# Low halves of the gate-projection weights (phases GA and GB) formed by an accumulating DMA instead of a Vector subtraction

A Trainium2 kernel in raw Bass, reviewed for correctness before it was run.

## The reference

~~~python
import jax, jax.numpy as jnp
from jax import lax
import numpy as np
D_MODEL = 1024
BATCH = 1
SEQ = 512
DEPTH = 2
DEC_BATCH = 8
DEC_SEQ = 8
PAST_LEN = 4096
PAGE_SIZE = 128
N_META = 16
RET_HEADS = 4
RET_DK = 256
RET_DV = 512
RET_QK = RET_HEADS * RET_DK
RET_V = RET_HEADS * RET_DV
CHUNK = 128
ROPE_BASE = 10000.0
LRU_WIDTH = 1536
LRU_BLOCKS = 16
LRU_BLOCK = LRU_WIDTH // LRU_BLOCKS
CONV_W = 4
LRU_C = 8.0
EPS = 1e-6
SPLIT_IDX = (RET_QK,
             2 * RET_QK,
             2 * RET_QK + RET_V,
             2 * RET_QK + 2 * RET_V,
             2 * RET_QK + 2 * RET_V + LRU_WIDTH,
             2 * RET_QK + 2 * RET_V + 2 * LRU_WIDTH,
             2 * RET_QK + 2 * RET_V + 2 * LRU_WIDTH + D_MODEL)
IN_COLS = 2 * RET_QK + 2 * RET_V + 2 * LRU_WIDTH + 2 * D_MODEL
kernel_name = "hybrid_retention_rglru_meta_step"
def rmsnorm(x, g):
    xf = x.astype(jnp.float32)
    y = xf * lax.rsqrt(jnp.mean(xf * xf, axis=-1, keepdims=True) + EPS)
    return (y * g.astype(jnp.float32)).astype(x.dtype)
def rope(x, pos):
    half = x.shape[-1] // 2
    inv = ROPE_BASE ** (-jnp.arange(half, dtype=jnp.float32) / half)
    ang = pos.astype(jnp.float32)[:, None] * inv[None, :]
    cos = jnp.cos(ang)[None, :, None, :]
    sin = jnp.sin(ang)[None, :, None, :]
    xf = x.astype(jnp.float32)
    x1, x2 = xf[..., :half], xf[..., half:]
    return jnp.concatenate([x1 * cos - x2 * sin, x2 * cos + x1 * sin], axis=-1)
def retention_log_gamma():
    return jnp.log1p(-(2.0 ** (-5.0 - jnp.arange(RET_HEADS, dtype=jnp.float32))))
def retention_chunk(q, k, v, S, log_g):
    L = q.shape[1]
    idx = jnp.arange(L, dtype=jnp.float32)
    diff = idx[:, None] - idx[None, :]
    decay = jnp.where((diff >= 0)[None], jnp.exp(log_g[:, None, None] * jnp.maximum(diff, 0.0)[None]), 0.0)
    scores = jnp.einsum('blhd,bmhd->bhlm', q, k) * decay[None]
    inner = jnp.einsum('bhlm,bmhe->blhe', scores, v)
    cross_decay = jnp.exp(log_g[None, :] * (idx[:, None] + 1.0))
    cross = jnp.einsum('blhd,bhde->blhe', q, S) * cross_decay[None, :, :, None]
    state_decay = jnp.exp(log_g[None, :] * (L - 1.0 - idx)[:, None])
    S_new = jnp.exp(log_g * L)[None, :, None, None] * S + jnp.einsum(
        'blhd,blhe->bhde', k * state_decay[None, :, :, None], v)
    return inner + cross, S_new
def retention_prompt(q, k, v, log_g):
    B = q.shape[0]
    S0 = jnp.zeros((B, RET_HEADS, RET_DK, RET_DV), jnp.float32)
    o_meta, S = retention_chunk(q[:, :N_META], k[:, :N_META], v[:, :N_META], S0, log_g)
    def to_chunks(t):
        t = t[:, N_META:]
        n = t.shape[1] // CHUNK
        return t.reshape((B, n, CHUNK) + t.shape[2:]).swapaxes(0, 1)
    def body(S_c, qkv):
        qc, kc, vc = qkv
        o, S_n = retention_chunk(qc, kc, vc, S_c, log_g)
        return S_n, o
    S, o = lax.scan(body, S, (to_chunks(q), to_chunks(k), to_chunks(v)))
    o = o.swapaxes(0, 1).reshape(B, -1, RET_HEADS, RET_DV)
    return jnp.concatenate([o_meta, o], axis=1), S
def group_norm(o, g):
    mu = jnp.mean(o, axis=-1, keepdims=True)
    var = jnp.mean(jnp.square(o - mu), axis=-1, keepdims=True)
    y = (o - mu) * lax.rsqrt(var + EPS)
    B, L = o.shape[0], o.shape[1]
    return y.reshape(B, L, RET_V) * g.astype(jnp.float32)
def causal_conv(xb, buf, w, b):
    L = xb.shape[1]
    xp = jnp.concatenate([buf.astype(xb.dtype), xb], axis=1)
    y = b + sum(xp[:, j:j + L] * w[j] for j in range(CONV_W))
    return y, xp[:, -(CONV_W - 1):]
def rglru(xc, h0, w_r, b_r, w_i, b_i, lam):
    B, L, W = xc.shape
    xf = xc.astype(jnp.float32)
    xblk = xf.reshape(B, L, LRU_BLOCKS, LRU_BLOCK)
    r = jax.nn.sigmoid(jnp.einsum('blnc,ncd->blnd', xblk, w_r.astype(jnp.float32)).reshape(B, L, W) + b_r.astype(jnp.float32))
    i = jax.nn.sigmoid(jnp.einsum('blnc,ncd->blnd', xblk, w_i.astype(jnp.float32)).reshape(B, L, W) + b_i.astype(jnp.float32))
    log_a = -LRU_C * r * jax.nn.softplus(-lam.astype(jnp.float32))
    a = jnp.exp(log_a)
    bterm = jnp.sqrt(-jnp.expm1(2.0 * log_a)) * (i * xf)
    bterm = bterm.at[:, 0].add(a[:, 0] * h0.astype(jnp.float32))
    def comb(left, right):
        a1, b1 = left
        a2, b2 = right
        return a1 * a2, a2 * b1 + b2
    _, h = lax.associative_scan(comb, (a, bterm), axis=1)
    return h, h[:, -1]
def mixer_layer(x, pos, S0, conv_buf, h0, is_prompt, ln_g, w_in, cw, cb, w_r, b_r, w_i, b_i, lam, gn_g, w_a, w_b, w_o):
    B, L, _ = x.shape
    xn = rmsnorm(x, ln_g)
    proj = xn @ w_in
    q, k, v, z_a, x_b, z_b, g_a, g_b = jnp.split(proj, SPLIT_IDX, axis=-1)
    q = rope(q.reshape(B, L, RET_HEADS, RET_DK), pos)
    k = rope(k.reshape(B, L, RET_HEADS, RET_DK), pos) * (RET_DK ** -0.5)
    v = v.reshape(B, L, RET_HEADS, RET_DV).astype(jnp.float32)
    log_g = retention_log_gamma()
    if is_prompt:
        ret, S_new = retention_prompt(q, k, v, log_g)
    else:
        ret, S_new = retention_chunk(q, k, v, S0.astype(jnp.float32), log_g)
    o_a = group_norm(ret, gn_g).astype(x.dtype) * jax.nn.silu(z_a)
    xc, conv_new = causal_conv(x_b, conv_buf, cw, cb)
    h, h_last = rglru(xc, h0, w_r, b_r, w_i, b_i, lam)
    o_b = h.astype(x.dtype) * jax.nn.silu(z_b)
    merged = jax.nn.sigmoid(g_a) * (o_a @ w_a) + jax.nn.sigmoid(g_b) * (o_b @ w_b)
    return x + merged @ w_o, S_new, conv_new, h_last
def setup_inputs(seed: int = 0) -> dict:
    key = jax.random.key(seed)
    ks = jax.random.split(key, 24)
    f32 = jnp.float32
    a0 = jax.random.uniform(ks[12], (DEPTH, LRU_WIDTH), f32, 0.9, 0.999)
    return {
        "x_prompt": jax.random.normal(ks[0], (BATCH, SEQ, D_MODEL), f32),
        "x_sample": jax.random.normal(ks[1], (DEC_BATCH, DEC_SEQ, D_MODEL), f32),
        "state_ret": 0.3 * jax.random.normal(ks[2], (DEPTH, DEC_BATCH, RET_HEADS, RET_DK, RET_DV), f32),
        "state_conv": jax.random.normal(ks[3], (DEPTH, DEC_BATCH, CONV_W - 1, LRU_WIDTH), f32),
        "state_rglru": 0.5 * jax.random.normal(ks[4], (DEPTH, DEC_BATCH, LRU_WIDTH), f32),
        "meta_tokens": jax.random.normal(ks[5], (N_META, D_MODEL), f32),
        "ln_gain": 1.0 + 0.02 * jax.random.normal(ks[6], (DEPTH, D_MODEL), f32),
        "w_in": jax.random.normal(ks[7], (DEPTH, D_MODEL, IN_COLS), f32) * D_MODEL ** -0.5,
        "conv_w": jax.random.normal(ks[8], (DEPTH, CONV_W, LRU_WIDTH), f32) * CONV_W ** -0.5,
        "conv_b": 0.01 * jax.random.normal(ks[9], (DEPTH, LRU_WIDTH), f32),
        "w_r": jax.random.normal(ks[10], (DEPTH, LRU_BLOCKS, LRU_BLOCK, LRU_BLOCK), f32) * LRU_BLOCK ** -0.5,
        "b_r": 0.01 * jax.random.normal(ks[11], (DEPTH, LRU_WIDTH), f32),
        "w_i": jax.random.normal(ks[13], (DEPTH, LRU_BLOCKS, LRU_BLOCK, LRU_BLOCK), f32) * LRU_BLOCK ** -0.5,
        "b_i": 0.01 * jax.random.normal(ks[14], (DEPTH, LRU_WIDTH), f32),
        "lru_lambda": jnp.log(a0) - jnp.log1p(-a0),
        "gn_gain": 1.0 + 0.02 * jax.random.normal(ks[15], (DEPTH, RET_V), f32),
        "w_a": jax.random.normal(ks[16], (DEPTH, RET_V, D_MODEL), f32) * RET_V ** -0.5,
        "w_b": jax.random.normal(ks[17], (DEPTH, LRU_WIDTH, D_MODEL), f32) * LRU_WIDTH ** -0.5,
        "w_o": jax.random.normal(ks[18], (DEPTH, D_MODEL, D_MODEL), f32) * D_MODEL ** -0.5,
        "final_gain": 1.0 + 0.02 * jax.random.normal(ks[19], (D_MODEL,), f32),
    }
def reference(x_prompt, x_sample, state_ret, state_conv, state_rglru, meta_tokens, ln_gain, w_in, conv_w, conv_b,
              w_r, b_r, w_i, b_i, lru_lambda, gn_gain, w_a, w_b, w_o, final_gain):
    B = x_prompt.shape[0]
    meta = jnp.broadcast_to(meta_tokens.astype(x_prompt.dtype)[None], (B, N_META, D_MODEL))
    xp = jnp.concatenate([meta, x_prompt], axis=1)
    pos_p = jnp.arange(xp.shape[1], dtype=jnp.int32)
    xs = x_sample
    pos_s = PAST_LEN + jnp.arange(xs.shape[1], dtype=jnp.int32)
    ret_p, conv_p, h_p, ret_s, conv_s, h_s = [], [], [], [], [], []
    for l in range(DEPTH):
        params = (ln_gain[l], w_in[l], conv_w[l], conv_b[l], w_r[l], b_r[l], w_i[l], b_i[l], lru_lambda[l],
                  gn_gain[l], w_a[l], w_b[l], w_o[l])
        xp, S_pl, c_pl, h_pl = mixer_layer(
            xp, pos_p, None, jnp.zeros((B, CONV_W - 1, LRU_WIDTH), xp.dtype),
            jnp.zeros((B, LRU_WIDTH), jnp.float32), True, *params)
        xs, S_sl, c_sl, h_sl = mixer_layer(
            xs, pos_s, state_ret[l], state_conv[l], state_rglru[l], False, *params)
        ret_p.append(S_pl); conv_p.append(c_pl); h_p.append(h_pl)
        ret_s.append(S_sl); conv_s.append(c_sl); h_s.append(h_sl)
    y_prompt = rmsnorm(xp, final_gain)[:, N_META:]
    y_sample = rmsnorm(xs, final_gain)
    return (y_prompt, y_sample,
            jnp.stack(ret_p), jnp.stack(conv_p), jnp.stack(h_p),
            jnp.stack(ret_s), jnp.stack(conv_s), jnp.stack(h_s))
_drawn_inputs = setup_inputs
def setup_inputs(seed=0):
    import zlib
    import numpy as np
    out = dict(_drawn_inputs(seed))
    spreads = {}
    factors = {'b_r': 23.056, 'b_i': 8.0, 'gn_gain': 6.314, 'final_gain': 8.029}
    for name, (base, spread) in spreads.items():
        noise = np.random.default_rng([zlib.crc32(name.encode()), seed]).standard_normal(out[name].shape)
        drawn = base * np.exp(spread * noise) if base else spread * noise
        out[name] = __import__('jax').numpy.asarray(drawn.astype(out[name].dtype))
    for name, factor in factors.items():
        out[name] = (out[name] * factor).astype(out[name].dtype)
    return out
~~~

## The kernel before

This version passed the check below.

Parts that the change does not touch are left out, as marked.

~~~python
import concourse.bass as bass
from concourse import mybir
from contextlib import ExitStack
import numpy as np
D_MODEL, DEPTH, SEQ, N_META = 1024, 2, 512, 16
DEC_BATCH, DEC_SEQ, PAST_LEN = 8, 8, 4096
HEADS, DK, DV = 4, 256, 512
LRU, LRU_BLOCK, CONV_W, LRU_C = 1536, 96, 4, 8.0
EPS, ROPE_BASE = 1e-6, 10000.0
P = 128
TP = N_META + SEQ
TS = DEC_BATCH * DEC_SEQ
T = TP + TS
HALF = T // 2
HALVES = ((0, HALF), (HALF, T))
KT = D_MODEL // P
LT = LRU // P
GROUPS = 4
TB = 5
TAIL = T - 4 * P
TAILP = TP - 4 * P
BLK = [P, P, P, P, TAIL]
RING = 4
AHEAD = 3
S_RING = 4
PAIRS = ((0, 0), (0, 1), (1, 0), (1, 1), (1, 2), (2, 1), (2, 2))
GATE_ROWS = (((0, 0, 96),), ((0, 96, 128), (1, 0, 64)), ((1, 64, 128), (2, 0, 32)), ((2, 0, 128),))
GATE_RECTS = ((1, 0, 96, 128, 96, 128), (1, 2, 96, 128, 0, 64), (1, 1, 0, 64, 96, 128), (1, 3, 0, 64, 0, 64),
              (2, 3, 64, 128, 64, 128), (2, 5, 64, 128, 0, 32), (2, 4, 0, 32, 64, 128), (2, 6, 0, 32, 0, 32),
              (0, 0, 0, 128, 0, 128), (3, 6, 0, 128, 0, 128))
SCORE_JOBS = (((0, 0, 256, 0),), ((1, 0, P, 0), (2, 0, P, P)), ((3, 0, P, 0), (4, 0, TAIL, P)))
INNER = (((0, 0),), ((0, P), (1, 2 * P)), ((2, 3 * P),), ((3, 4 * P),))
STAGES = ((0, 1), (2,), (3,))
LATE = 2 * P
KEY_BLOCKS = ((0, 1), (2, 3), (4,))
STACK = 4
QUAD = 32
PAIRED = 2
GROWS = 4
GREW = 2 * PAIRED + 2 * STACK
ORDER = (0, 2, 5, 7, 1, 3, 4, 6)
RAW = 4
VALUE_ORDER = (4, 0, 1, 2, 3)
LOADS = ((0, 1), (1, 2), (2, 4), (4, 6), (6, 8))
WARM = 10
# ... lines 46 to 54 left out
PARTS = len(pieces(0))
SC_TAIL = 5 * P
SC_W = SC_TAIL + P
ROWS = 32
XPAD = TP + 3 + DEC_BATCH * (DEC_SEQ + 3)
C_COS, C_SIN = 0, T
C_D4 = 2 * T
C_KD = C_D4 + HEADS * TAIL
C_GQ = C_KD + HEADS * TB
C_G8 = C_GQ + HEADS * DEC_SEQ
C_ID = C_G8 + HEADS
C_W = C_ID + P
L_LN, L_GN = 0, KT
L_CW = L_GN + HEADS * 4
L_CB = L_CW + LT * CONV_W
L_BR = L_CB + LT
L_BI = L_BR + LT
L_LAM = L_BI + LT
L_CST = L_LAM + LT
L_H0 = L_CST + LT * DEC_BATCH * 3
L_W = L_H0 + LT * DEC_BATCH
SEQS = 1 + DEC_BATCH
def constants():
# ... lines 78 to 81 left out
    pos = np.concatenate([np.arange(TP), np.tile(PAST_LEN + np.arange(DEC_SEQ), DEC_BATCH)]).astype(np.float32)
# ... lines 83 to 106 left out
class Phase:
    def __init__(self, before, passes, units, jobs):
        ring = [name for name, _ in jobs if name[0] != "apart"]
        self.passes, self.units, self.count = passes, units, len(ring)
# ... lines 111 to 120 left out
        self.full = full
        assert done == units and len(ring) % RING == 0 and units % RING == 0
        self.after = (self.job0 + passes * len(ring), self.unit0 + passes * units, self.full0 + passes * full)
def halves(name, ends):
    return [((name, 0), 0), ((name, 1), ends)]
def phases():
    r = []
    for t in range(4):
        r += halves(("proj", t), 1)
    r += [(("apart", u), 1) for u in range(3)] + [(("v", j), j // 3) for j in range(4)]
    for t in range(8, 11):
        slot = [(("grown", t - 8, i), 0) for i in range(2)]
# ... lines 133 to 138 left out
        if t == 9:
            r += [(("score", n), 0) for n in range(len(SCORE_JOBS))]
    r += [(("inner", j), 0) for j in range(4)] + [((("proj", 10), 1), 1)]
    r += [(("oT", c), 0) for c in range(4)] + [((("proj", 11), 0), 0), (("oT", 4), 0), ((("proj", 11), 1), 1)]
# ... lines 143 to 145 left out
    for g in range(2):
        def apart(which):
            return [(("apart", g, which, gate, n), 0) for gate in range(2) for n in range(2)]
        for t in range(5):
            l += halves(("proj", g, t), 1)
        l += apart(0) + halves(("proj", g, 5), 1) + apart(1)
        for gate in range(2):
            l += halves(("gate", g, 3, gate), 0)
        l += apart(2)
    four = [x for t in range(4) for x in halves(("proj", t), 1)]
    b = []
# ... lines 157 to 159 left out
    at = (0, 0, 0)
    for name, passes, units, jobs in (("R", HEADS, 16, r), ("L", 2, 12, l), ("GA", 2, 4, four), ("GB", 2, 4, four),
                                      ("B", 1, 12, b), ("O", 2, 4, four)):
        out[name] = Phase(at, passes, units, jobs)
        at = out[name].after
    return out, at
PH, (JOBS_LAYER, UNITS_LAYER, FULL_LAYER) = phases()
UNITS = DEPTH * UNITS_LAYER
def trunk(nc, x_in, w_units, gate_w, packs, final_gain, consts, decay, state_ret,
          y_out, ret_p, ret_s, conv_out, h_out):
    f32, f32r = mybir.dt.float32, mybir.dt.float32r
    ALU, ACT = mybir.AluOpType, mybir.ActivationFunctionType
    MUL, ADD, SUB = ALU.mult, ALU.add, ALU.subtract
    ds = bass.ds
    ctx = ExitStack()
    with ctx:
# ... lines 176 to 182 left out
        xn_hi, xn_lo = keep("xn_hi", [P, KT, T], f32r), keep("xn_lo", [P, KT, T], f32r)
        w_hi = keep("w_hi", [P, RING, 1024], f32r)
        top[0] = (top[0] + 31) // 32 * 32
        w_raw = alias("w_raw", top[0], [P, RING, 1024])
        w_lo = keep("w_lo", [P, RING, 1024], f32r)
        acc = keep("acc", [P, KT, T])
        cst = keep("cst", [P, C_W])
# ... lines 190 to 211 left out
        R = place([("qk", [P, 4, T], f32), ("qk_hi", [P, 4, T], f32r), ("vo", [P, TB * 512], f32),
# ... lines 213 to 260 left out
        Nr = place([("sq", [P, 2, T], f32), ("sqs", [P, KT // 2, T], f32)], region)
        sq, sqs = (Nr[n][1] for n in ("sq", "sqs"))
        assert region + (2 + KT // 2) * T * 4 <= R["vo"][0]
        Xr = place([("xg_hi", [P, KT, T], f32r), ("xg_lo", [P, KT, T], f32r)], R["vo"][0])
        xg_hi, xg_lo = Xr["xg_hi"][1], Xr["xg_lo"][1]
        assert Xr["xg_lo"][0] + KT * T * 4 <= min(R["kst"][0], Mr["xT"][0])
        trig = alias("trig", R["sc"][0], [P, 2, T])
        rstd = alias("rstd", nc.sbuf_usable_end // 32 * 32 - T * 4, [P, T])
        assert R["S"][0] + S_RING * 2 * DV * 4 <= nc.sbuf_usable_end // 32 * 32 - T * 4
        assert 2 * T <= 2 * SC_W
        xnf = alias("xnf", R["zz"][0] + 2 * T * 4, [P, 2, T])
        rot_k = alias("rot_k", R["kst"][0], [P, 2, T])
        assert R["kst"][0] + 2 * T * 4 <= R["kst3"][0]
        yT = alias("yT", Lr["xpad"][0], [P, KT, T])
        cos, sin = cst[:, C_COS:C_COS + T], cst[:, C_SIN:C_SIN + T]
        ident = cst[:, C_ID:C_ID + P]
        x_scr = nc.dram_tensor("x_scr", [DEPTH - 1, P, KT * T], f32, kind="Internal").ap()
        k_scr = nc.dram_tensor("k_scr", [TAIL // 8, STACK, 8, DK], f32, kind="Internal").ap()
        v_scr = nc.dram_tensor("v_scr", [TAIL // 8, STACK, 8, DV], f32, kind="Internal").ap()
        pair = [ctx.enter_context(nc.psum_tensor(f"bank{i}", [P, 2 * 512], f32)) for i in range(RING // 2)]
        pair += [ctx.enter_context(nc.psum_tensor(n, [P, 2 * 512], f32)) for n in ("sums", "last")]
        bank = [pair[i // 2][:, i % 2 * 512:i % 2 * 512 + 512] for i in range(RING)]
        sums = [pair[2][:, 0:512], pair[2][:, 512:1024]]
        v_last, o_last = pair[3][:, 0:512], pair[3][:, 512:1024]
        grown = sums + [v_last, o_last]
        def first_grown(c, i):
            return grown[i] if i < PAIRED else psum_of("R", ("grown", c, i - PAIRED))
        kt_bank = [sums[0], sums[1], sums[0]]
        def sem(name):
            return ctx.enter_context(nc.semaphore(name))
        unit_in = [sem(f"unit_in{i}") for i in range(RING)]
        unit_hi, unit_lo, unit_done = sem("unit_hi"), sem("unit_lo"), sem("unit_done")
        psum_full = sem("psum_full")
        bank_free = [sem(f"bank_free{i}") for i in range(RING)]
        const_in, trig_in, ones_ready, x_ready, x_stored, x_again = (sem(n) for n in (
            "const_in", "trig_in", "ones_ready", "x_ready", "x_stored", "x_again"))
        gain_in = sem("gain_in")
        xgh_ready, xg_ready = sem("xgh_ready"), sem("xg_ready")
        x_init = [sem(f"x_init{i}") for i in range(len(LOADS))]
        first_in, first_hi_ready, first_lo_ready, eps_ready = (sem(n) for n in (
            "first_in", "first_hi_ready", "first_lo_ready", "eps_ready"))
        sq_ready, sqs_ready, sum_ready, std_ready, xnf_ready, xnh_ready, xn_ready = (sem(n) for n in (
            "sq_ready", "sqs_ready", "sum_ready", "std_ready", "xnf_ready", "xnh_ready", "xn_ready"))
        lam_ready, lamexp_ready, par_ready = sem("lam_ready"), sem("lamexp_ready"), sem("par_ready")
        oapl_ready = sem("oapl_ready")
        qz_clear = sem("qz_clear")
        lp_in, dec_in, qk_ready = sem("lp_in"), sem("dec_in"), sem("qk_ready")
        qkh_ready, qkl_ready, kt_full, kt_free, kt_ready, kth_ready = (sem(n) for n in (
            "qkh_ready", "qkl_ready", "kt_full", "kt_free", "kt_ready", "kth_ready"))
        vth_ready, scm_ready, sch_ready, zero_ready, rest_ready, scr_in, st_in = (sem(n) for n in (
            "vth_ready", "scm_ready", "sch_ready", "zero_ready", "rest_ready", "scr_in", "st_in"))
        vscr_in = sem("vscr_in")
        v_tail_full, v_tail_ready = sem("v_tail_full"), sem("v_tail_ready")
        zt_ready, ktok_ready, vtok_ready, sc_ready = (sem(n) for n in (
            "zt_ready", "ktok_ready", "vtok_ready", "sc_ready"))
        oraw_ready, o_last_full, var_ready, rsd_ready, on_ready = (sem(n) for n in (
            "oraw_ready", "o_last_full", "var_ready", "rsd_ready", "on_ready"))
        s_in = [sem(f"s_in{i}") for i in range(S_RING)]
        s_out = [sem(f"s_out{i}") for i in range(S_RING)]
        s_upd, sp_ready, sp_out = sem("s_upd"), sem("sp_ready"), sem("sp_out")
        spx_hi, spx_lo, tail_full, state_full = sem("spx_hi"), sem("spx_lo"), sem("tail_full"), sem("state_full")
        grown_full, grown_free = sem("grown_full"), sem("grown_free")
        oa_ready, oah_ready, oal_ready, r_done, ret_stored = (sem(n) for n in (
            "oa_ready", "oah_ready", "oal_ready", "r_done", "ret_stored"))
        gwh_ready, gwl_ready, xch_ready, xcl_ready = (sem(n) for n in (
            "gwh_ready", "gwl_ready", "xch_ready", "xcl_ready"))
        gw_free, gw_in = sem("gw_free"), [sem("gw_in0"), sem("gw_in1")]
        xb_ready, xc_ready, zlt_ready, i_ready, at_ready, sqrt_ready, ob_ready = (sem(n) for n in (
            "xb_ready", "xc_ready", "zlt_ready", "i_ready", "at_ready", "sqrt_ready", "ob_ready"))
        gate_free, mix_in = sem("gate_free"), [sem("mix_in0"), sem("mix_in1")]
        lru_left = sem("lru_left")
        lru_out, obh_ready, obl_ready = sem("lru_out"), sem("obh_ready"), sem("obl_ready")
        ga_ready, ga_used, gb_ready = sem("ga_ready"), sem("ga_used"), sem("gb_ready")
        mg_ready, mgh_ready, mgl_ready = sem("mg_ready"), sem("mgh_ready"), sem("mgl_ready")
        yg_ready, y_ready, y_stored, passed = sem("yg_ready"), sem("y_ready"), sem("y_stored"), sem("passed")
        def wait_job(eng, ph, l, it, name):
            p = PH[ph]
            if p.ends[name]:
                eng.wait_ge(unit_done, l * UNITS_LAYER + it * p.units + (p.unit0 + p.nth[name]))
            else:
                eng.wait_ge(psum_full, l * FULL_LAYER + it * p.full + (p.full0 + p.nth[name]))
        def apart(eng):
            eng.sem_inc(passed, 1)
        def psum_of(ph, name):
            return bank[PH[ph].index[name] % RING]
        def freed(ph, name):
            return bank_free[PH[ph].index[name] % RING]
        def wait_bank(eng, ph, l, it, name):
            p = PH[ph]
            n = p.index[name]
            eng.wait_ge(bank_free[n % RING], l * (JOBS_LAYER // RING) + it * (p.count // RING)
                        + ((p.job0 + n) // RING + 1))
        GROUP = [4] + [KT] * DEPTH
        NORM_AT = {1: (0, 1), 2: (2, 3), 3: (4, 5), 4: (6,), 5: (7,)}
        def buffer(n, k):
            return k % 2
        def added(n, k):
            each = [sum(1 for j in range(KT) if j % g) for g in GROUP]
            return sum(each[:n]) + sum(1 for j in range(k + 1) if j % GROUP[n])
        def is_value(u):
            at = u % UNITS_LAYER
            return at < HEADS * 16 and 4 <= at % 16 < 8
        def arrived(u):
            return 16 * sum(2 if is_value(n) else 1 for n in range(u % RING, u + 1, RING))
        def v_bank(j):
            return psum_of("R", ("v", j)) if j < 4 else v_last
        def split_hi(act, ph, l, it, i):
            p = PH[ph]
            n = i + AHEAD
            if l * UNITS_LAYER + it * p.units + p.unit0 + n >= UNITS:
                return
            act.wait_ge(unit_in[n % RING], arrived(l * UNITS_LAYER + it * p.units + p.unit0 + n))
            act.activation(w_hi[:, n % RING, :], w_raw[:, n % RING, :], ACT.Copy).then_inc(unit_hi, 1)
        def split_lo(dve, ph, l, it, i):
            p = PH[ph]
            n = i + AHEAD
            if l * UNITS_LAYER + it * p.units + p.unit0 + n >= UNITS:
                return
            dve.wait_ge(unit_hi, l * UNITS_LAYER + it * p.units + (p.unit0 + n + 1))
            dve.tensor_tensor(w_lo[:, n % RING, :], w_raw[:, n % RING, :], w_hi[:, n % RING, :].bitcast(f32),
                              SUB).then_inc(unit_lo, 1)
        block = ctx.enter_context(nc.Block())
        @block.sync
        def _(sp):
            def load_x(n):
                a, b = LOADS[n]
                sp.dma_start(acc[:, a:b, :].rearrange("p k t -> p (k t)"), x_in[:, a * T:b * T])\
                    .then_inc(x_init[n], 16)
            def load_unit(i):
                sp.dma_start(w_raw[:, i, :], w_units[i]).then_inc(unit_in[i], 16)
            load_x(0)
            sp.dma_start(w_raw[:, 0, 0:4 * P], w_units[0][:, 0:4 * P]).then_inc(first_in, 16)
            load_x(1)
            load_x(2)
            sp.dma_start(w_raw[:, 0, 4 * P:8 * P], w_units[0][:, 4 * P:8 * P]).then_inc(unit_in[0], 16)
            load_x(3)
            load_unit(1)
            load_x(4)
            sp.dma_start(cst[:, 0:C_D4], consts[:, 0:C_D4]).then_inc(trig_in, 16)
            load_unit(2)
            sp.dma_start(cst[:, C_D4:C_W], consts[:, C_D4:C_W]).then_inc(const_in, 16)
            load_unit(3)
            sp.dma_start(fgain[:, :], final_gain).then_inc(const_in, 16)
            sp.wait_ge(zero_ready, 1)
            sp.dma_start(k_scr[:, 3], kst3[0:TAIL, :].bitcast(f32)).then_inc(scr_in, 16)
            for n in range(2):
                sp.dma_start(v_scr[:, 3, :, n * DK:n * DK + DK], kst3[0:TAIL, :].bitcast(f32)).then_inc(vscr_in, 16)
            def key_rows(hh):
                sp.wait_ge(ktok_ready, hh + 1)
                if hh:
                    sp.wait_ge(st_in, hh * 64)
                for n, src in enumerate((ktok_hi, ktok_lo, ktok_hi)):
                    sp.dma_start(k_scr[:, n], src[0:TAIL, 4, :].bitcast(f32)).then_inc(scr_in, 16)
            def key_stack(hh):
# ... lines 415 to 431 left out
            def stacked(scr):
                return scr[2:10].rearrange("(g q) p r e -> (q p r) g e", g=2)
            for u in range(RING, UNITS):
                l, at = u // UNITS_LAYER, u % UNITS_LAYER
                sp.wait_ge(unit_done, u + 1 - RING)
                if is_value(u):
                    n = at % 16 - 4
                    for i in range(2):
                        k = 2 * n + i
                        sp.dma_start(w_raw[:, u % RING, i * DV:i * DV + DV].rearrange("p (c w) -> p c w", c=4),
                                     w_units[u - n:u - n + 4, :, k * P:k * P + P].rearrange("c p w -> p c w"))\
                            .then_inc(unit_in[u % RING], 16)
                else:
                    sp.dma_start(w_raw[:, u % RING, :], w_units[u]).then_inc(unit_in[u % RING], 16)
                if at < HEADS * 16:
                    hh = l * HEADS + at // 16
# ... lines 448 to 460 left out
        def _(pool):
            pool.memset(eps[:, :], EPS)
            pool.memset(minus_half[:, 0:TB], -0.5)
            pool.drain().then_inc(eps_ready, 1)
            pool.wait_ge(x_init[len(LOADS) - 1], 16)
            pool.dma_start(lp[:, KT:L_W], packs[0][:, KT:L_W]).then_inc(lp_in, 16)
            pool.dma_start(dec[:, :], decay[0]).then_inc(dec_in, 16)
# ... lines 468 to 471 left out
            for l in range(0, DEPTH):
# ... lines 473 to 479 left out
                for h in range(0, HEADS):
                    hh = l * HEADS + h
                    def uses(slot):
                        return len(range(slot, DEC_BATCH, S_RING))
                    def load_state(n):
                        s, b = n % S_RING, ORDER[n]
# ... lines 486 to 493 left out
                    if h == 0:
                        for k in range(KT):
                            pool.wait_ge(xnh_ready, l * KT + k + 1)
                            apart(pool)
                            pool.tensor_tensor(xn_lo[:, k, :], xnf[:, k % 2, :], xn_hi[:, k, :].bitcast(f32), SUB)\
                                .then_inc(xn_ready, 1)
# ... lines 500 to 503 left out
                    for pair in range(S_RING // PAIRED):
                        pool.wait_ge(s_upd, hh * (DEC_BATCH // PAIRED) + (pair + 1))
                        apart(pool)
                        for n in range(pair * PAIRED, pair * PAIRED + PAIRED):
                            store_state(n)
                        for n in range(pair * PAIRED, pair * PAIRED + PAIRED):
                            pool.wait_ge(s_out[n], (hh * uses(n) + 1) * 16)
                            apart(pool)
                            load_state(n + S_RING)
                    power(slice(0, 4), P, hh * 2 + 1)
                    power(slice(4, 5), P, hh * 2 + 2)
                    pool.wait_ge(on_ready, hh * 2 + 2)
                    for k in range(3):
                        what = (slice(None),) + pieces(l)[k]
                        pool.wait_ge(oah_ready, hh * PARTS + (k + 1))
                        apart(pool)
                        pool.tensor_tensor(oa_lo[what], oa[what], oa_hi[what].bitcast(f32), SUB).then_inc(oapl_ready, 1)
                    pool.dma_start(dec[:, :], decay[ds(h + 1, 1)].rearrange("o p w -> (o p) w")).then_inc(dec_in, 16)
                    pool.wait_ge(sp_ready, hh + 1)
                    apart(pool)
                    dst = ret_p[ds(l, 1), ds(h, 1), :].rearrange("l h (c p) e -> p (l h c) e", c=2)
                    pool.dma_start(dst, Sp[:, :, :]).then_inc(sp_out, 16)
                    for pair in range(S_RING // PAIRED, DEC_BATCH // PAIRED):
                        pool.wait_ge(s_upd, hh * (DEC_BATCH // PAIRED) + (pair + 1))
                        apart(pool)
                        for n in range(pair * PAIRED, pair * PAIRED + PAIRED):
                            store_state(n)
                    for s in range(S_RING):
                        pool.wait_ge(s_out[s], (hh * uses(s) + uses(s)) * 16)
                    pool.wait_ge(sp_out, hh * 16 + 16)
                    pool.sem_inc(ret_stored, 1)
                def load_gates(g):
                    pool.wait_ge(gw_free, l * 6 + (g + 1))
                    apart(pool)
                    src = gate_w[l * GROUPS + g].rearrange("p (a q c) -> p a q c", a=2, q=len(PAIRS))
                    dst = gw[:, g % 2, :, :].rearrange("p a (q c) -> p a q c", q=4)
                    for to, q, r0, r1, c0, c1 in GATE_RECTS:
                        pool.dma_start(dst[r0:r1, :, to, c0:c1], src[r0:r1, :, q, c0:c1]).then_inc(gw_in[g % 2], 16)
                def mix(g, to, tile, r0, r1, which):
                    left, right = (mix_hi, xc_hi) if which == 0 else (mix_lo, xc_lo)
                    pool.dma_start(left[r0:r1, to, :].bitcast(f32), right[r0:r1, tile, :].bitcast(f32))\
                        .then_inc(mix_in[to], 16)
                def mixes(g):
                    gg = l * GROUPS + g
                    pool.wait_ge(gw_free, l * 6 + g + 2)
                    for tiles_done, parts in ((2, ((0, 0, 96, 128), (0, 1, 0, 96), (1, 1, 64, 128))), (3, ((1, 2, 0, 64),))):
                        for which, ready in enumerate((xch_ready, xcl_ready)):
                            pool.wait_ge(ready, gg * 3 + tiles_done)
                            apart(pool)
                            for to, tile, r0, r1 in parts:
                                mix(g, to, tile, r0, r1, which)
                pool.wait_ge(gw_free, l * 6 + 1)
                pool.memset(gw[:, :, :, P:3 * P], 0.0)
                pool.drain()
                load_gates(0)
                load_gates(1)
                mixes(0)
                load_gates(2)
                mixes(1)
                load_gates(3)
                mixes(2)
                mixes(3)
                pool.wait_ge(ob_ready, l * LT + LT)
                apart(pool)
                pool.dma_start(xT[:, :, :].rearrange("p k t -> p (k t)"), x_in if l == 0 else x_scr[l - 1])\
                    .then_inc(x_again, 16)
                pool.dma_start(lp[:, :], packs[ds(l + 1, 1)].rearrange("o p w -> (o p) w")).then_inc(lp_in, 16)
                pool.dma_start(conv_out[ds(l, 1)].rearrange("o p w -> (o p) w"),
                               conv_new[:, :, :, :].rearrange("p a b c -> p (a b c)")).then_inc(lru_out, 16)
                pool.dma_start(h_out[ds(l, 1)].rearrange("o p w -> (o p) w"),
                               h_new[:, :, :].rearrange("p a b -> p (a b)")).then_inc(lru_out, 16)
                pool.wait_ge(lru_out, l * 32 + 32)
                pool.sem_inc(lru_left, 1)
                if l + 1 < DEPTH:
                    pool.wait_ge(x_ready, l * KT + KT)
                    pool.dma_start(x_scr[l], acc[:, :, :].rearrange("p k t -> p (k t)")).then_inc(x_stored, 16)
            pool.wait_ge(lru_out, 32 * DEPTH)
            pool.wait_ge(lp_in, 16 * (DEPTH + 1))
            pool.wait_ge(dec_in, 16 * (DEPTH * HEADS + 1))
            pool.wait_ge(x_stored, 16 * (DEPTH - 1))
        @block.scalar
        def _(act):
            def root(n, which=(0, 1)):
                if 0 in which:
                    act.activation(tiny[:, 1, :], ones[:, 0:LT], ACT.Sqrt)
                for i in which:
                    a, b = cut_of_norm(n)[i]
                    act.wait_ge(sum_ready, 2 * n + i + 1)
                    act.activation(rstd[:, a:b], sums[i][:, 0:b - a], ACT.Sqrt, scale=1.0 / D_MODEL,
                                   bias=eps[:, 0:1]).then_inc(std_ready, 1)
            def square(n, k, of, cols=slice(0, T)):
                if k % GROUP[n]:
                    before = [j for j in range(k) if j % GROUP[n] and buffer(n, j) == buffer(n, k)]
                    if before:
                        act.wait_ge(sqs_ready, added(n, before[-1]))
                    act.activation(sq[:, buffer(n, k), cols], of, ACT.Square).then_inc(sq_ready, 1)
                else:
                    act.activation(sqs[:, k // GROUP[n], cols], of, ACT.Square).then_inc(sq_ready, 1)
            def final_gained(k, a, b):
                act.activation(yT[:, k, a:b], acc[:, k, a:b], ACT.Copy, scale=fgain[:, k:k + 1]).then_inc(yg_ready, 1)
            def gain_hi(l, k):
                act.activation(xg_hi[:, k, :], acc[:, k, :], ACT.Copy, scale=lp[:, L_LN + k:L_LN + k + 1])\
                   .then_inc(xgh_ready, 1)
            def first_hi(i):
                act.wait_ge(unit_in[i], 16)
                act.activation(w_hi[:, i, :], w_raw[:, i, :], ACT.Copy).then_inc(unit_hi, 1)
            act.dma_start(lp[:, 0:KT], packs[0][:, 0:KT]).then_inc(gain_in, 16)
            act.wait_ge(ones_ready, 1)
            act.activation(tiny[:, 1, :], ones[:, 0:LT], ACT.Square)
            act.wait_ge(gain_in, 16)
            act.wait_ge(x_init[0], 16)
            gain_hi(0, 0)
            act.wait_ge(first_in, 16)
            act.activation(w_hi[:, 0, 0:4 * P], w_raw[:, 0, 0:4 * P], ACT.Copy).then_inc(first_hi_ready, 1)
            act.wait_ge(x_init[1], 16)
            gain_hi(0, 1)
            for n in range(2, len(LOADS)):
                act.wait_ge(x_init[n], 16)
                for k in range(*LOADS[n]):
                    gain_hi(0, k)
                if n == 2:
                    act.wait_ge(unit_in[0], 16)
                    act.activation(w_hi[:, 0, 4 * P:8 * P], w_raw[:, 0, 4 * P:8 * P], ACT.Copy).then_inc(unit_hi, 1)
                elif n == 3:
                    first_hi(1)
# ... lines 629 to 632 left out
            for l in range(0, DEPTH):
# ... lines 634 to 638 left out
                for h in range(0, HEADS):
                    hh = l * HEADS + h
                    def tanh_z(i, which=(0, 1)):
                        for n in which:
                            a, b = cut(l)[n]
                            name = (("proj", i), n)
                            wait_job(act, "R", l, h, name)
                            act.activation(zz[:, i - 8, a:b], psum_of("R", name)[:, 0:b - a], ACT.Tanh, scale=0.5)\
                               .then_inc(zt_ready, 1)
                    def high_state(stage):
# ... lines 649 to 712 left out
                act.wait_ge(ret_stored, l * HEADS + (HEADS + 1))
                act.sem_inc(gw_free, 2)
                act.wait_ge(lru_left, l + 1)
                act.wait_ge(lam_ready, l + 1)
                act.activation(tiny[:, 1, :], tiny[:, 0, :], ACT.Exp, scale=-1.0).then_inc(lamexp_ready, 1)
                def xb(it, g, t):
                    gg = l * GROUPS + it * 2 + g
                    if t == 0:
                        act.wait_ge(xc_ready, gg * 3 + 1)
                        apart(act)
                    act.activation(xpad[:, t, TP + 3:].rearrange("p (b x) -> p b x", b=DEC_BATCH)[:, :, 0:3],
                                   lp[:, ds(it * (6 * DEC_BATCH * 3) + (L_CST + (g * 3 + t) * DEC_BATCH * 3),
# ... lines 725 to 743 left out
                def high_xc(gg, t):
                    act.wait_ge(xc_ready, gg * 3 + (t + 2))
                    apart(act)
                    act.activation(xc_hi[:, t, :], xc[:, t, :], ACT.Copy).then_inc(xch_ready, 1)
                def tanh_zl(it, g, t):
                    gg = l * GROUPS + it * 2 + g
                    if t < 2 and gg >= 1:
                        act.wait_ge(ob_ready, (gg - 1) * 3 + t + 1)
                        apart(act)
                    elif t == 2 and gg >= 2:
                        act.wait_ge(ob_ready, (gg - 2) * 3 + t + 1)
                        apart(act)
                    for n, (a, b) in enumerate(cut(l)):
                        name = (("proj", g, 3 + t), n)
                        wait_job(act, "L", l, it, name)
                        act.activation(zl_of(g, t)[:, a:b], psum_of("L", name)[:, 0:b - a], ACT.Tanh, scale=0.5)\
                           .then_inc(zlt_ready, 1)
                def gates(it, g, which):
# ... lines 762 to 779 left out
                def tanh_g(ph, it, i):
                    for n, (a, b) in enumerate(cut(l)):
# ... lines 782 to 786 left out
                        act.activation(sg[:, ds(it * 4 + i, 1), a:b].rearrange("p o t -> p (o t)"),
                                       psum_of(ph, name)[:, 0:b - a], ACT.Tanh, scale=0.5)\
                           .then_inc(freed(ph, name), 1)
                        act.drain().then_inc(ga_ready if ph == "GA" else gb_ready, 1)
                xb(0, 0, 0)
                split_hi(act, "L", l, 0, 0)
                for it in range(0, 2):
                    for g in range(2):
                        gg = l * GROUPS + it * 2 + g
                        xb(it, g, 1)
                        split_hi(act, "L", l, it, g * 6 + 1)
                        act.wait_ge(gw_in[g], (l * 2 + it + 1) * 16 * len(GATE_RECTS))
                        act.activation(gw_hi[:, :, :], gw[:, g, :, :], ACT.Copy).then_inc(gwh_ready, 1)
                        high_xc(gg, 0)
# ... lines 801 to 885 left out
        def _(dve):
# ... lines 887 to 898 left out
            def add_square(n, k, cols=slice(0, T), count=None):
                if k % GROUP[n]:
                    part = sqs[:, k // GROUP[n], cols]
                    dve.wait_ge(sq_ready, n * KT + k + 1 if count is None else count)
                    dve.tensor_tensor(part, part, sq[:, buffer(n, k), cols], ADD).then_inc(sqs_ready, 1)
            def gain_lo(l, k):
                dve.wait_ge(xgh_ready, l * KT + k + 1)
                dve.scalar_tensor_tensor(xg_lo[:, k, :], acc[:, k, :], lp[:, L_LN + k:L_LN + k + 1],
                                         xg_hi[:, k, :].bitcast(f32), MUL, SUB).then_inc(xg_ready, 1)
            def first_lo(i):
                dve.wait_ge(unit_hi, i + 1)
                dve.tensor_tensor(w_lo[:, i, :], w_raw[:, i, :], w_hi[:, i, :].bitcast(f32), SUB).then_inc(unit_lo, 1)
            dve.wait_ge(gain_in, 16)
            for n, (a, b) in enumerate(LOADS):
                dve.wait_ge(x_init[n], 16)
# ... lines 914 to 919 left out
                elif n == 2:
                    dve.wait_ge(unit_hi, 1)
                    dve.tensor_tensor(w_lo[:, 0, 4 * P:8 * P], w_raw[:, 0, 4 * P:8 * P],
                                      w_hi[:, 0, 4 * P:8 * P].bitcast(f32), SUB).then_inc(unit_lo, 1)
                elif n == 3:
                    first_lo(1)
# ... lines 926 to 929 left out
            for l in range(0, DEPTH):
# ... lines 931 to 956 left out
                for h in range(0, HEADS):
# ... lines 958 to 973 left out
                    def grow_four(c):
                        dve.wait_ge(grown_full, hh * GROWS + (PAIRED + c + 1))
                        for s in range(S_RING):
                            dve.wait_ge(s_in[s], (hh * (DEC_BATCH // S_RING) + 2) * 16)
                            dve.scalar_tensor_tensor(S[:, s, c, :], S[:, s, c, :], cst[:, ds(h + C_G8, 1)],
                                                     grown[s][:, :], MUL, ADD).then_inc(grown_free, 1)
                            if c == 1 and s % PAIRED:
                                dve.drain().then_inc(s_upd, 1)
# ... lines 982 to 1199 left out
                    for two in range(KT // 2):
                        for n, (a, b) in enumerate(cut(l)):
                            for m in (2 * two, 2 * two + 1):
# ... lines 1203 to 1207 left out
                                else:
                                    dve.tensor_tensor(acc[:, m, a:b], psum_of("R", name)[:, 0:b - a], acc[:, m, a:b],
                                                      ADD).then_inc(freed("R", name), 1)
                            if n == 0 and two % 2 == 0:
                                grow_four(two // 2)
# ... lines 1213 to 1243 left out
                def conv(it, g, t):
# ... lines 1245 to 1260 left out
                    dve.scalar_tensor_tensor(xc[:, t, TP:T].rearrange("p (b x) -> p b x", b=DEC_BATCH),
                                             xs[:, :, 3:11], w(3), cs[:, :, 0:8], MUL, ADD).then_inc(xc_ready, 1)
                def silu(it, g, t):
                    gg = l * GROUPS + it * 2 + g
# ... lines 1265 to 1341 left out
                for it in range(0, 2):
                    for i in range(4):
                        if (it, i) not in ((0, 0), (0, 1)):
                            split_lo(dve, "GA", l, it, i)
                        for n, (a, b) in enumerate(cut(l)):
                            dve.wait_ge(ga_ready, l * 16 + it * 8 + (i * 2 + n + 1))
                            at = acc[:, ds(it * 4 + i, 1), a:b].rearrange("p o t -> p (o t)")
                            dve.scalar_tensor_tensor(at, sg[:, ds(it * 4 + i, 1), a:b].rearrange("p o t -> p (o t)"),
                                                     1.0, at, ADD, MUL).then_inc(ga_used, 1)
                dve.drain()
                for k in range(LT):
# ... lines 1353 to 1364 left out
                for m in range(KT):
# ... lines 1366 to 1374 left out
                    dve.drain()
                    dve.tensor_tensor(acc[:, m, first:], acc[:, m, first:], sg[:, m, first:], ADD).then_inc(mg_ready, 1)
                    if m >= 1:
                        low_merged(m - 1)
# ... lines 1379 to 1439 left out
        def _(pe):
# ... lines 1441 to 1448 left out
            def wait_unit(ph, l, it, i):
                p = PH[ph]
                pe.wait_ge(unit_lo, l * UNITS_LAYER + it * p.units + (p.unit0 + i + 1))
            def project(ph, l, it, tile, i, which=(0, 1), left=None):
                x_hi, x_lo = left or (xn_hi, xn_lo)
# ... lines 1454 to 1806 left out
def kernel(**inputs):
# ... lines 1808 to 1836 left out
    for name, v in ins.items():
        v = np.ascontiguousarray(v)
        arrays[f"in_{name}"] = v
        args.append(nc.dram_tensor(f"in_{name}", v.shape, mybir.dt.from_np(v.dtype), kind="ExternalInput").ap())
    for name, shape in outs.items():
        args.append(nc.dram_tensor(f"out_{name}", shape, mybir.dt.float32, kind="ExternalOutput").ap())
# ... lines 1843 to 1852 left out
~~~

## The change

For the sixteen weight units per layer of phases GA and GB, the change takes the subtraction `w_raw - w_hi` off the Vector engine. The Scalar engine rounds the unit into `w_hi`, then overwrites the raw copy with `-w_hi`. That copy shares its bytes with `w_lo`, so a GpSimd DMA with `accum_op=ADD` adds the unit from DRAM again and leaves the low half in place. The Vector engine then only waits for that DMA and passes the count on through `unit_lo`.

~~~diff
--- before.py
+++ after.py
@@ -293,9 +293,9 @@
         psum_full = sem("psum_full")
         bank_free = [sem(f"bank_free{i}") for i in range(RING)]
         const_in, trig_in, ones_ready, x_ready, x_stored, x_again = (sem(n) for n in (
             "const_in", "trig_in", "ones_ready", "x_ready", "x_stored", "x_again"))
-        gain_in = sem("gain_in")
+        gain_in, minus_hi, lo_in = sem("gain_in"), sem("minus_hi"), sem("lo_in")
         xgh_ready, xg_ready = sem("xgh_ready"), sem("xg_ready")
         x_init = [sem(f"x_init{i}") for i in range(len(LOADS))]
         first_in, first_hi_ready, first_lo_ready, eps_ready = (sem(n) for n in (
             "first_in", "first_hi_ready", "first_lo_ready", "eps_ready"))
@@ -363,19 +363,30 @@
         def arrived(u):
             return 16 * sum(2 if is_value(n) else 1 for n in range(u % RING, u + 1, RING))
         def v_bank(j):
             return psum_of("R", ("v", j)) if j < 4 else v_last
+        GATED = range(PH["GA"].unit0, PH["GB"].after[1])
+        def gated(l, at):
+            return l * len(GATED) + at - GATED.start
         def split_hi(act, ph, l, it, i):
             p = PH[ph]
             n = i + AHEAD
             if l * UNITS_LAYER + it * p.units + p.unit0 + n >= UNITS:
                 return
             act.wait_ge(unit_in[n % RING], arrived(l * UNITS_LAYER + it * p.units + p.unit0 + n))
             act.activation(w_hi[:, n % RING, :], w_raw[:, n % RING, :], ACT.Copy).then_inc(unit_hi, 1)
+            if it * p.units + p.unit0 + n in GATED:
+                act.drain()
+                act.activation(w_raw[:, n % RING, :], w_hi[:, n % RING, :].bitcast(f32), ACT.Copy, scale=-1.0)\
+                   .then_inc(minus_hi, 1)
         def split_lo(dve, ph, l, it, i):
             p = PH[ph]
             n = i + AHEAD
             if l * UNITS_LAYER + it * p.units + p.unit0 + n >= UNITS:
+                return
+            if it * p.units + p.unit0 + n in GATED:
+                dve.wait_ge(lo_in, 16 * (gated(l, it * p.units + p.unit0 + n) + 1))
+                dve.sem_inc(unit_lo, 1)
                 return
             dve.wait_ge(unit_hi, l * UNITS_LAYER + it * p.units + (p.unit0 + n + 1))
             dve.tensor_tensor(w_lo[:, n % RING, :], w_raw[:, n % RING, :], w_hi[:, n % RING, :].bitcast(f32),
                               SUB).then_inc(unit_lo, 1)
@@ -562,8 +573,15 @@
                 mixes(1)
                 load_gates(3)
                 mixes(2)
                 mixes(3)
+                def add_raw(at):
+                    pool.wait_ge(minus_hi, gated(l, at) + 1)
+                    apart(pool)
+                    pool.dma_start(w_lo[:, at % RING, :], w_units[l * UNITS_LAYER + at], accum_op=ADD)\
+                        .then_inc(lo_in, 16)
+                for at in GATED[0:4]:
+                    add_raw(at)
                 pool.wait_ge(ob_ready, l * LT + LT)
                 apart(pool)
                 pool.dma_start(xT[:, :, :].rearrange("p k t -> p (k t)"), x_in if l == 0 else x_scr[l - 1])\
                     .then_inc(x_again, 16)
@@ -573,8 +591,10 @@
                 pool.dma_start(h_out[ds(l, 1)].rearrange("o p w -> (o p) w"),
                                h_new[:, :, :].rearrange("p a b -> p (a b)")).then_inc(lru_out, 16)
                 pool.wait_ge(lru_out, l * 32 + 32)
                 pool.sem_inc(lru_left, 1)
+                for at in GATED[4:]:
+                    add_raw(at)
                 if l + 1 < DEPTH:
                     pool.wait_ge(x_ready, l * KT + KT)
                     pool.dma_start(x_scr[l], acc[:, :, :].rearrange("p k t -> p (k t)")).then_inc(x_stored, 16)
             pool.wait_ge(lru_out, 32 * DEPTH)
~~~

## The check

The check is the build for the chip, then a run in the instruction-level simulator with its race detector on. The run must end, and the outputs must be finite and agree with the reference within bounds. The ways it can end:

A. it passes
B. a data race: two accesses to the same memory (SBUF, PSUM or DRAM) that nothing orders, a PSUM bank conflict among them
C. a semaphore race: a wait that different increments can meet, or an increment or clear that is not ordered with a wait and can change what the wait sees
D. deadlock or hang: instructions wait on each other for ever, whether the build finds the cycle, the simulator stops, or the run times out
E. NaN or inf turns up in an output or on the way
F. wrong values: finite, but they differ from the reference by more than the check allows
G. a read of memory that was never written or still holds another tile's data, or an access out of bounds
H. the build refuses the kernel: no space, an operand or instruction that the hardware rules do not allow, or a check of the builder such as low-precision accumulation
I. the chip stops the program with an error

## The review, before the run

**Layout and indices.** `w_raw` is an alias at `top[0]`, and `w_lo` is kept at that same address. Writing `-w_hi` to `w_raw` and accumulating into `w_lo` therefore meets the same bytes. The phases have 64, 24, 8, 8, 12 and 8 units, so GATED is 88..103 of 124. All phase starts are multiples of 4, so `at % RING` and `n % RING` name the same slot. `gated` gives 0..15, then 16..31. Safe.

**Scalar order.** `act.drain()` stands between the write of `w_hi` and its reading. `minus_hi` has one producer, in order. Safe.

**Slot reuse.** The chain is `unit_in`, `minus_hi`, accumulate, `lo_in`, `unit_lo`, PE, `unit_done`, reload. It holds only if the `lo_in` wait proves that its own DMA has landed.

**Numerics and dtypes.** Raw minus hi is exact in fp32, and the float32r destination makes the DMA cast. Cast and accumulate both need the GpSimd queue, which is used. Whether the builder accepts the two together is not shown.

**The `lo_in` counts.** All sixteen DMAs of a layer increment one semaphore. The Vector engine waits for intermediate values with `dve.wait_ge(lo_in, 16 * (gated(...) + 1))`.

- Within `GATED[0:4]` and within `GATED[4:]`, DMA k+1 is held back only by `pool.wait_ge(minus_hi, gated(l, at) + 1)`. Its unit can be loaded once unit k-3 is done, and none of that requires DMA k to have landed.
- In GA, unit i+4 is split after unit i is done. The DMAs of i+1, i+2 and i+3 may all be open then. Only unit k+4 truly waits for unit k.
- GA0 to GA3 can be issued back to back if GpSimd comes late out of `mixes(3)`.
- With GA0 and GA1 open, a wait for 16 can be met by increments of either. PE could then read a `w_lo` that still holds part of `-w_hi`.

The Trainium skill's page "DMA: Bandwidth & Descriptors" describes this case. Two DMAs in flight on one semaphore can satisfy the earlier threshold before the earlier one has landed, and it asks for one semaphore per in-flight slot.

The older code follows that everywhere visible: `unit_in[i]`, `s_in[i]`, `s_out[i]`, `x_init[n]`, `first_in` and `trig_in`. Where several DMAs share a semaphore, as in `gw_in` and `lru_out`, the visible waits are for the total.

**`unit_lo`.** It now mixes `dve.sem_inc(unit_lo, 1)` with increments on `tensor_tensor` completion. At the change from L11 to GA0, the bare increment follows only the `lo_in` wait. It is not worked out here whether that wait also covers L11's subtraction. Vector work in between may close this, but the lines are not shown.

**Deadlock.** The Vector engine now waits for GpSimd's program order in two places.

- `add_raw(GA0)` stands after `mixes(3)`, which needs the last `xcl_ready`. If the Vector engine calls `split_lo("L", 1, 9)` before producing that, both wait for ever.
- The split for GA4 is `split_lo("GA", l, 0, 1)`. The GA loop skips (0,0) and (0,1), so this call comes earlier. GpSimd issues GA4 only in `GATED[4:]`, after `ob_ready >= l*LT+LT`. If GA4's split comes before the last `ob_ready`, there is a cycle.

The calls are in lines left out, so neither risk can be closed. GA4's cycle would strike after GA0 to GA3 had already used the shared semaphore.

**Other.** `accum_op` reads bytes that the Scalar engine has written, so nothing is uninitialised. `w_units` is only read. The end-of-program guard never meets a gated unit.

**Least trusted place:** `.then_inc(lo_in, 16)` in `add_raw`, with the stepwise waits in `split_lo`. A semaphore per ring slot would remove the ambiguity.

A 0.14, B 0.05, C 0.46, D 0.23, E 0.01, F 0.03, G 0.01, H 0.06, I 0.01

Forecast: C

## The result

The version read memory that it had not written, or went out of bounds.

~~~text
RuntimeError: Attempt to read data for sbuf tensor w_lo_53 (id: 10) accessed memory that's potentially conflicting with
  - w_raw_52 (line 182, 
~~~

## The repair

A later version passed the same check. Against the failing version:

~~~diff
--- before.py
+++ after.py
@@ -288,19 +288,19 @@
         kt_bank = [sums[0], sums[1], sums[0]]
         def sem(name):
             return ctx.enter_context(nc.semaphore(name))
         unit_in = [sem(f"unit_in{i}") for i in range(RING)]
         unit_hi, unit_lo, unit_done = sem("unit_hi"), sem("unit_lo"), sem("unit_done")
         psum_full = sem("psum_full")
         bank_free = [sem(f"bank_free{i}") for i in range(RING)]
         const_in, trig_in, ones_ready, x_ready, x_stored, x_again = (sem(n) for n in (
             "const_in", "trig_in", "ones_ready", "x_ready", "x_stored", "x_again"))
-        gain_in, minus_hi, lo_in = sem("gain_in"), sem("minus_hi"), sem("lo_in")
+        gain_in, minus_hi, lo_in = sem("gain_in"), sem("minus_hi"), [sem(f"lo_in{i}") for i in range(RING)]
         xgh_ready, xg_ready = sem("xgh_ready"), sem("xg_ready")
         x_init = [sem(f"x_init{i}") for i in range(len(LOADS))]
         first_in, first_hi_ready, first_lo_ready, eps_ready = (sem(n) for n in (
             "first_in", "first_hi_ready", "first_lo_ready", "eps_ready"))
         sq_ready, sqs_ready, sum_ready, std_ready, xnf_ready, xnh_ready, xn_ready = (sem(n) for n in (
             "sq_ready", "sqs_ready", "sum_ready", "std_ready", "xnf_ready", "xnh_ready", "xn_ready"))
         lam_ready, lamexp_ready, par_ready = sem("lam_ready"), sem("lamexp_ready"), sem("par_ready")
         oapl_ready = sem("oapl_ready")
         qz_clear = sem("qz_clear")
@@ -370,27 +370,27 @@
         def split_hi(act, ph, l, it, i):
             p = PH[ph]
             n = i + AHEAD
             if l * UNITS_LAYER + it * p.units + p.unit0 + n >= UNITS:
                 return
             act.wait_ge(unit_in[n % RING], arrived(l * UNITS_LAYER + it * p.units + p.unit0 + n))
             act.activation(w_hi[:, n % RING, :], w_raw[:, n % RING, :], ACT.Copy).then_inc(unit_hi, 1)
             if it * p.units + p.unit0 + n in GATED:
                 act.drain()
-                act.activation(w_raw[:, n % RING, :], w_hi[:, n % RING, :].bitcast(f32), ACT.Copy, scale=-1.0)\
+                act.activation(w_lo[:, n % RING, :], w_hi[:, n % RING, :].bitcast(f32), ACT.Copy, scale=-1.0)\
                    .then_inc(minus_hi, 1)
         def split_lo(dve, ph, l, it, i):
             p = PH[ph]
             n = i + AHEAD
             if l * UNITS_LAYER + it * p.units + p.unit0 + n >= UNITS:
                 return
             if it * p.units + p.unit0 + n in GATED:
-                dve.wait_ge(lo_in, 16 * (gated(l, it * p.units + p.unit0 + n) + 1))
+                dve.wait_ge(lo_in[n % RING], 16 * (gated(l, it * p.units + p.unit0 + n) // RING + 1))
                 dve.sem_inc(unit_lo, 1)
                 return
             dve.wait_ge(unit_hi, l * UNITS_LAYER + it * p.units + (p.unit0 + n + 1))
             dve.tensor_tensor(w_lo[:, n % RING, :], w_raw[:, n % RING, :], w_hi[:, n % RING, :].bitcast(f32),
                               SUB).then_inc(unit_lo, 1)
         block = ctx.enter_context(nc.Block())
         @block.sync
         def _(sp):
             def load_x(n):
@@ -572,33 +572,33 @@
                 load_gates(2)
                 mixes(1)
                 load_gates(3)
                 mixes(2)
                 mixes(3)
                 def add_raw(at):
                     pool.wait_ge(minus_hi, gated(l, at) + 1)
                     apart(pool)
                     pool.dma_start(w_lo[:, at % RING, :], w_units[l * UNITS_LAYER + at], accum_op=ADD)\
-                        .then_inc(lo_in, 16)
-                for at in GATED[0:4]:
+                        .then_inc(lo_in[at % RING], 16)
+                for at in GATED[0:5]:
                     add_raw(at)
                 pool.wait_ge(ob_ready, l * LT + LT)
                 apart(pool)
                 pool.dma_start(xT[:, :, :].rearrange("p k t -> p (k t)"), x_in if l == 0 else x_scr[l - 1])\
                     .then_inc(x_again, 16)
                 pool.dma_start(lp[:, :], packs[ds(l + 1, 1)].rearrange("o p w -> (o p) w")).then_inc(lp_in, 16)
                 pool.dma_start(conv_out[ds(l, 1)].rearrange("o p w -> (o p) w"),
                                conv_new[:, :, :, :].rearrange("p a b c -> p (a b c)")).then_inc(lru_out, 16)
                 pool.dma_start(h_out[ds(l, 1)].rearrange("o p w -> (o p) w"),
                                h_new[:, :, :].rearrange("p a b -> p (a b)")).then_inc(lru_out, 16)
                 pool.wait_ge(lru_out, l * 32 + 32)
                 pool.sem_inc(lru_left, 1)
-                for at in GATED[4:]:
+                for at in GATED[5:]:
                     add_raw(at)
                 if l + 1 < DEPTH:
                     pool.wait_ge(x_ready, l * KT + KT)
                     pool.dma_start(x_scr[l], acc[:, :, :].rearrange("p k t -> p (k t)")).then_inc(x_stored, 16)
             pool.wait_ge(lru_out, 32 * DEPTH)
             pool.wait_ge(lp_in, 16 * (DEPTH + 1))
             pool.wait_ge(dec_in, 16 * (DEPTH * HEADS + 1))
             pool.wait_ge(x_stored, 16 * (DEPTH - 1))
         @block.scalar
~~~

## Which parts matter

Each of these was run through the same check:

- only the part of the repair at lines 379 to 379 (from `act.activation(w_raw[:, n % RING, :], w_hi[:, n % RING, :].bitcast(f32`) of the failing version: failed with a semaphore race ("SemaphoreRace: DVE (I-6110) waits for semaphore $120 lo_in >= 16, which can be met by Pool (I-1211) (incremented it to 16) and also by Pool (I-1214) (incremented it to 32): on hardware the wait may pass after either.")
- only the part of the repair at lines 595 to 595 (from `for at in GATED[4:]:`) of the failing version: read memory that it had not written, or went out of bounds, as before
- the repair without its part at lines 379 to 379 (from `act.activation(w_raw[:, n % RING, :], w_hi[:, n % RING, :].bitcast(f32`) of the failing version: read memory that it had not written, or went out of bounds, as before
- the repair without its part at lines 595 to 595 (from `for at in GATED[4:]:`) of the failing version: read memory that it had not written, or went out of bounds, as before

## Why

`w_raw` and `w_lo` are two tensors over one region. The code has `w_raw = alias("w_raw", top[0], [P, RING, 1024])` and, right after it, `w_lo = keep("w_lo", [P, RING, 1024], f32r)`. The tool message confirms that they overlap: reading `w_lo_53` met bytes "potentially conflicting with" `w_raw_52`. The simulator keeps track of which tensor last wrote an SBUF byte, and refuses a read such as this one through another.

The old path keeps that rule. `dve.tensor_tensor(w_lo[...], w_raw[...], w_hi[...].bitcast(f32), SUB)` reads the slot as `w_raw` and writes it as `w_lo`. Every later read of `w_lo` therefore finds bytes written under that name.

For a gated unit the new order of events is:
1. SP loads the unit through `w_raw`.
2. Scalar rounds it into `w_hi`, then writes the negative with `act.activation(w_raw[:, n % RING, :], ...)`. The bytes still belong to `w_raw`.
3. GpSimd issues `pool.dma_start(w_lo[:, at % RING, :], ..., accum_op=ADD)`. An accumulate reads its destination before writing it, so it reads `w_lo` where `w_raw` wrote last.

The printed message is cut off and does not name the reading instruction. The accumulate fits best. A TensorE read of `w_lo` is meant to follow the accumulate.

**What removes it.** Line 379, where the repair writes `-w_hi` through `w_lo`. With that line alone the read fault goes away and a semaphore race appears. The whole repair without it fails as before. If the two names start at one address, as the two allocation lines indicate, and if writing the already rounded `-w_hi` as float32r leaves it unchanged, the same bytes are written either way. The line then puts the write under the name that is read next, and no data on the chip changes. For this message it satisfies the check rather than changing what is computed.

**What removes the second fault.** The per-slot `lo_in` hunks have nothing to do with the read. They answer the race behind it: DVE's wait `lo_in >= 16` could be met by the DMA that brought it to 16 or by the one that brought it to 32.
- The value 16 is `gated` = 0 in layer 0.
- The two increments are therefore those of `GATED[0]` and `GATED[1]`.
- With `lo_in[n % RING]` and `gated // RING + 1`, the next increment on a slot comes from a unit four later. That unit cannot load before the earlier one is done.
- This is a real cure.

**The split of `GATED`.** Changing only line 595 to `GATED[5:]` leaves the read fault. The repair without it also fails in this class. It then has `GATED[0:5]` and `GATED[4:]`, so `GATED[4]` (unit 92, slot 0) is accumulated twice. The second accumulate can meet a slot that SP has already reloaded through `w_raw` for `GATED[8]`. That would give the same kind of message from a new cause. The message of that run is not printed, so this is inferred.

**Not settled.** No run keeps `GATED[0:4]` and `GATED[4:]` together with the other hunks. In Pool's code, `add_raw(GATED[4])` stands after the wait on `ob_ready`. Whether DVE's wait for that unit comes before the last `ob_ready` increment lies in lines left out. A deadlock there is possible but not run.

## On a chip

The refused read itself should do no harm on a chip: by the two allocation lines both names cover the same bytes, and `minus_hi` orders the Scalar write before the accumulate, so only the checker objects to the name. The shared `lo_in` behind it could do harm: the Trainium skill's page "DMA: Bandwidth & Descriptors" reports stale data when two DMAs in flight share one semaphore.

## The review in hindsight

The review missed the first fault and gave G 0.01. The step that went wrong is "`accum_op` reads bytes that the Scalar engine has written, so nothing is uninitialised." It took written bytes to be enough and did not ask under which tensor they were written. The layout paragraph had already found the alias and called it "Safe" because the write and the accumulate "meets the same bytes".

The two changed lines show the fault side by side: `act.activation(w_raw[...` is the last writer and `pool.dma_start(w_lo[..., accum_op=ADD)` is the next reader. The unchanged `tensor_tensor` shows the rule being kept, since it reads `w_raw` and writes `w_lo` before anything reads `w_lo`.

The forecast C named a fault that is really there. With line 379 alone repaired, the tool reports exactly that `lo_in` race, on the pair GA0 and GA1 that the review worked out, and the repair uses the per-slot semaphores it asked for. It was second in line, hidden behind the read. The GA4 deadlock that the review raised is not decided by any run.

## What to carry to other kernels

Where two tensors alias one region, list for each read the tensor name of the last write, and not only whether the bytes were written; the simulator can refuse a read under the other name. An accumulating DMA reads its destination, so put its starting value there through the same tensor that the DMA names. When several DMAs can be in flight and a wait must single out one of them, not take their total, give each slot its own semaphore. When a list of issues is cut in two, check that every item falls in exactly one part.
